# A change to a kernel

A Trainium2 kernel in Tile for eight cores. Each change is traced through the code before it is run; then its result is given, and at the end why.

## The inputs

From the reference program:

~~~python
D_MODEL = 1024
BATCH = 1
SEQ = 512
DEPTH = 1
DEC_BATCH = 1
DEC_SEQ = 1024
PAST_LEN = 128
HEAD_DIM = 128
A_Q_HEADS = 8
A_KV_HEADS = 2
A_HALF_WINDOW = 128
A_BLOCK = 128
B_GROUPS = ((128, 1), (512, 4), (2048, 16))
B_HEADS = 4
B_BLOCK = 64
D_FF = 4 * D_MODEL
ROPE_THETA = 10000.0
EPS = 1e-6
NEG = -1e30
A_Q = A_Q_HEADS * HEAD_DIM
A_KV = A_KV_HEADS * HEAD_DIM
B_W = B_HEADS * HEAD_DIM
N_B = len(B_GROUPS)
D_IN = A_Q + 2 * A_KV + 3 * N_B * B_W + 2 * D_MODEL
kernel_name = "hybrid_window_dilated_encoder"
_drawn_inputs = setup_float32
def setup_float32(seed: int = 0) -> dict:
    key = jax.random.key(0)
    ks = jax.random.split(key, 14)
    f32 = jnp.float32
    def nrm(k, shape, scale):
        return jax.random.normal(k, shape, f32) * scale
    return {
        "x_prompt": nrm(ks[0], (BATCH, SEQ, D_MODEL), 1.0),
        "x_sample": nrm(ks[1], (DEC_BATCH, DEC_SEQ, D_MODEL), 1.0),
        "w_in": nrm(ks[2], (DEPTH, D_MODEL, D_IN), D_MODEL ** -0.5),
        "sink": nrm(ks[3], (DEPTH, A_Q_HEADS), 0.5),
        "w_a": nrm(ks[4], (DEPTH, A_Q, D_MODEL), A_Q ** -0.5),
        "w_b": nrm(ks[5], (DEPTH, B_W, D_MODEL), B_W ** -0.5),
        "w_o": nrm(ks[6], (DEPTH, D_MODEL, D_MODEL), D_MODEL ** -0.5),
        "g_pre_mix": 1.0 + nrm(ks[7], (DEPTH, D_MODEL), 0.1),
        "g_post_mix": 1.0 + nrm(ks[8], (DEPTH, D_MODEL), 0.1),
        "g_pre_mlp": 1.0 + nrm(ks[9], (DEPTH, D_MODEL), 0.1),
        "g_post_mlp": 1.0 + nrm(ks[10], (DEPTH, D_MODEL), 0.1),
        "w_1": nrm(ks[11], (DEPTH, D_MODEL, D_FF), D_MODEL ** -0.5),
        "w_2": nrm(ks[12], (DEPTH, D_FF, D_MODEL), D_FF ** -0.5),
    }
def setup_float32(seed=0):
    import zlib
    import numpy as np
    out = dict(_drawn_inputs(seed))
    spreads = {}
    factors = {'sink': 8.0}
    for name, (base, spread) in spreads.items():
        noise = np.random.default_rng([zlib.crc32(name.encode()), seed]).standard_normal(out[name].shape)
        drawn = base * np.exp(spread * noise) if base else spread * noise
        out[name] = __import__('jax').numpy.asarray(drawn.astype(out[name].dtype))
    for name, factor in factors.items():
        out[name] = (out[name] * factor).astype(out[name].dtype)
    return out
def setup_inputs():
    return {k: jnp.asarray(v).astype(jnp.bfloat16) for k, v in setup_float32(0).items()}
~~~

## The kernel

This version passes the check below.

~~~python
from contextlib import ExitStack
import numpy as np
import ml_dtypes
import concourse.bass as bass
from concourse import mybir
BF = mybir.dt.bfloat16
F32 = mybir.dt.float32
ACT = mybir.ActivationFunctionType
ALU = mybir.AluOpType
AX = mybir.AxisListType
GROUPS = [list(range(8))]
EPS = 1e-6
NEG = -1e30
SQ = float(128.0 ** -0.5)
CORES = ("core_a", "core_b", "hbm")
def input_shard_spec():
    return {"x_prompt": (None, CORES, None), "x_sample": (None, CORES, None)}
def _bf(a):
    return np.ascontiguousarray(a.astype(ml_dtypes.bfloat16))
def _token_pos(r):
    a, b = np.arange(32), np.arange(64)
    return np.concatenate([64 * r + 2 * a, 64 * r + 2 * a + 1, 128 * r + 2 * b, 128 * r + 2 * b + 1])
def _tables():
    inv = np.power(10000.0, -np.arange(64, dtype=np.float32) / 64).astype(np.float32)
    t = np.zeros((8, 128, 2, 192), np.float32)
    for r in range(8):
        ang = inv[:, None] * _token_pos(r).astype(np.float32)[None, :]
        t[r, :64, 0] = t[r, 64:, 0] = np.cos(ang)
        t[r, :64, 1] = np.sin(ang)
        t[r, 64:, 1] = -np.sin(ang)
    return _bf(t)
NAT_S = np.concatenate([2 * np.arange(64), 2 * np.arange(64) + 1])
NAT_P = np.concatenate([64 * s + 2 * np.arange(32) + e for s in range(2) for e in range(2)])
MA, MB1, MB4, MB16, NM = (3, 0), (10, 6), 14, 17, 18
def _masks():
    m = np.zeros((2, 128, NM, 128), np.float32)
    def put(p, i, ok):
        m[p, :, i] = np.where(ok, 0.0, NEG)
    o = np.arange(128)
    for p in range(2):
        for seq, nat in ((0, NAT_P), (1, NAT_S)):
            for j in range(3):
                put(p, MA[seq] + j, np.abs(nat[None, :] + 128 * (j - 1) - nat[:, None]) <= 128)
            for j in range(4):
                put(p, MB1[seq] + j, np.abs(nat[None, :] + 128 * (j - 1) - (2 * o + p)[:, None]) <= 64)
        for j in range(3):
            d = o[None, :] + 128 * (j - 1) - o[:, None]
            put(p, MB4 + j, (np.abs(d) <= 128) & (d % 2 == 0))
        put(p, MB16, (o[None, :] - o[:, None]) % 8 == 0)
    return _bf(m)
def kernel(tc, ins, outs):
    nc = tc.nc
    rope_d = nc.inline_tensor(_tables(), name="c_rope")
    mask_d = nc.inline_tensor(_masks(), name="c_mask")
    id_d = nc.inline_tensor(_bf(np.eye(128)), name="c_id")
    pid = nc.partition_id()
    par = pid % 2
    whole = ExitStack()
    whole.enter_context(tc.manual_schedule(engines={mybir.EngineType.PE, mybir.EngineType.SP}))
    cp = whole.enter_context(tc.sbuf_pool(name="const", bufs=1))
    small = whole.enter_context(tc.sbuf_pool(name="small", bufs=6))
    wpool = whole.enter_context(tc.sbuf_pool(name="wpool", bufs=11))
    pp = whole.enter_context(tc.psum_pool(name="pp", bufs=2))
    phB = ExitStack()
    pb = phB.enter_context(tc.sbuf_pool(name="pb", bufs=1, side="right"))
    atp = phB.enter_context(tc.sbuf_pool(name="attn", bufs=3, side="right"))
    ph1 = ExitStack()
    p1 = ph1.enter_context(tc.sbuf_pool(name="p1", bufs=1))
    tmp = ph1.enter_context(tc.sbuf_pool(name="tmp", bufs=2))
    warm = small.tile([1, 1], F32, name="warm")
    nc.vector.memset(warm[:], 0.0)
    nc.scalar.activation(out=warm[:], in_=warm[:], func=ACT.Sqrt)
    NOWN = (64, 128)
    xo = [p1.tile([NOWN[k], 1024], BF, name=f"xo{k}") for k in range(2)]
    xv = [ins[nm][0].rearrange("(i two) d -> two i d", two=2) for nm in ("x_prompt", "x_sample")]
    def x_load(eng, k, e):
        h = NOWN[k] // 2
        eng.dma_start(out=xo[k][e * h:(e + 1) * h, :], in_=xv[k][e])
    x_load(nc.sync, 1, 0)
    x_load(nc.scalar, 1, 1)
    ident = cp.tile([128, 128], BF, name="ident")
    nc.sync.dma_start(out=ident[:], in_=id_d[:, :])
    grow = cp.tile([32, 128], BF, name="grow")
    gcols = cp.tile([128, 4, 8], F32, name="gcols")
    GAINS = ("g_pre_mix", "g_post_mix", "g_pre_mlp", "g_post_mlp")
    def g_load(eng, k):
        eng.dma_start(out=grow[8 * k:8 * k + 8, :], in_=ins[GAINS[k]][0].rearrange("(c p) -> c p", p=128))
    g_load(nc.scalar, 0)
    x_load(nc.sync, 0, 0)
    x_load(nc.sync, 0, 1)
    rope_t = cp.tile([128, 2, 192], BF, name="rope_t")
    queue = []
    SYNC = mybir.DependencyInfo(mybir.DependencyClass.Sync, mybir.DependencyReason.DATA)
    def load(out, in_):
        d = nc.sync.dma_start(out=out, in_=in_)
        if len(queue) >= 3:
            tc.add_manual_dep(d.ins, queue[-3], SYNC)
        queue.append(d.ins.name)
    def wunit(src, c, parts=2):
        t = wpool.tile([128, 4096], BF, name="wslot")
        v = t[:].rearrange("p (c n) -> p c n", c=c)
        n = v.shape[2] // parts
        for q in range(parts):
            load(v[:, :, q * n:(q + 1) * n], src[:, :, q * n:(q + 1) * n])
        return v
    w_in = ins["w_in"][0].rearrange("(c p) n -> p c n", p=128)
    win_unit = lambda col: wunit(w_in[:, :, col:col + 512], 8)
    wA = [win_unit(0)]
    nc.sync.dma_start(out=rope_t[:], in_=rope_d[bass.ds(pid, 1)].rearrange("o p k n -> (o p) k n"))
    wA += [win_unit(512 * k) for k in range(1, 3)]
    sinkb = cp.tile([128, 1], BF, name="sinkb")
    sinkf = cp.tile([128, 1], F32, name="sinkf")
    with nc.allow_non_contiguous_dma(reason="sink"):
        nc.sync.dma_start(out=sinkb[:], in_=ins["sink"][:, bass.ds(pid, 1)].to_broadcast([128, 1]))
    wB1 = [win_unit(3072 + 512 * k) for k in range(2)]
    for k in range(1, 4):
        g_load(nc.sync, k)
    mask = pb.tile([128, NM, 128], BF, name="mask")
    mask_src = mask_d[bass.ds(par, 1)].rearrange("o p j k -> (o p) j k")
    wB1.append(win_unit(3072 + 1024))
    load(mask[:, :6, :], mask_src[:, :6, :])
    eps1 = cp.tile([128, 1], F32, name="eps1")
    nc.vector.memset(eps1[:], 1024 * EPS)
    eps4 = cp.tile([128, 1], F32, name="eps4")
    nc.vector.memset(eps4[:], 4096 * EPS)
    ones = cp.tile([128, 128], BF, name="ones")
    nc.vector.memset(ones[:], 1.0)
    hTo = p1.tile([128, 8, 192], BF, name="hTo")
    hN = cp.tile([128, 8, 192], BF, name="hN")
    xTo = cp.tile([128, 8, 192], F32, name="xTo")
    rsn = cp.tile([128, 2], F32, name="rsn")
    rsd = cp.tile([128, 2], F32, name="rsd")
    rsT = cp.tile([128, 192], BF, name="rsT")
    ph0 = ExitStack()
    p0 = ph0.enter_context(tc.psum_pool(name="p0", bufs=4))
    def gains(lo, hi, pool, nm):
        pt = pool.tile([128, 4, 128], F32, name=nm)
        nc.tensor.matmul(pt[:, 0, :8 * (hi - lo)], lhsT=grow[:8 * hi] if lo == 0 else grow[:], rhs=ident[:8 * hi, 8 * lo:8 * hi], start=True, stop=True)
        nc.vector.tensor_scalar(out=gcols[:, lo:hi, :], in0=pt[:, 0, :8 * (hi - lo)].rearrange("p (k c) -> p k c", c=8),
                                scalar1=32.0, scalar2=None, op0=ALU.mult)
        if hi > 2:
            nc.vector.tensor_copy(gcols[:, 2, :], pt[:, 0, 8 * (2 - lo):8 * (3 - lo)])
    def transpose_in(k, q):
        n, o = NOWN[k], 64 * k
        pt = p0.tile([128, 4, 128], F32, name="p0")
        for kk in range(4):
            c = 4 * q + kk
            nc.tensor.matmul(pt[:, kk, :n], lhsT=xo[k][:, c * 128:(c + 1) * 128], rhs=ident[:n, :n], start=True, stop=True)
        nc.vector.tensor_tensor(out=hTo[:, 4 * q:4 * q + 4, o:o + n], in0=pt[:, :, :n],
                                in1=gcols[:, 0, 4 * q:4 * q + 4].unsqueeze(2).to_broadcast([128, 4, n]), op=ALU.mult)
        nc.scalar.copy(xTo[:, 4 * q:4 * q + 4, o:o + n], pt[:, :, :n])
    def norm_in(k):
        n = NOWN[k]
        ss = small.tile([128, 2], F32, name="ss")
        junk = tmp.tile([128, 1024], BF, name="junk", bufs=1)
        nc.scalar.activation(out=junk[:n], in_=xo[k][:], func=ACT.Square, accum_out=ss[:n, 0:1])
        nc.scalar.activation(out=ss[:n, 1:2], in_=ss[:n, 0:1], func=ACT.Sqrt, bias=eps1[:n])
        nc.vector.reciprocal(rsn[:n, k:k + 1], ss[:n, 1:2])
        nc.gpsimd.tensor_copy(rsd[:n, k:k + 1], rsn[:n, k:k + 1])
        if k == 0:
            nc.gpsimd.tensor_copy(rsd[64:128, 0:1], rsn[:64, 0:1])
        dg = small.tile([128, 128], BF, name="dg")
        nc.vector.tensor_scalar(out=dg[:n], in0=ident[:n], scalar1=rsn[:n, k:k + 1], scalar2=None, op0=ALU.mult)
        return dg
    gains(0, 1, p0, "p0")
    for q in range(2):
        transpose_in(1, q)
        transpose_in(0, q)
    dg = [norm_in(0), norm_in(1)]
    def norm_rows():
        pt = p0.tile([128, 512], F32, name="p0")
        for k in range(2):
            n, o = NOWN[k], 64 * k
            nc.tensor.matmul(pt[:, o:o + n], lhsT=ones[:n], rhs=dg[k][:n, :n], start=True, stop=True)
        nc.vector.tensor_tensor(out=rope_t[:], in0=rope_t[:], in1=pt[:, :192].unsqueeze(1).to_broadcast([128, 2, 192]), op=ALU.mult)
        nc.scalar.copy(rsT[:], pt[:, :192])
    cosb = lambda m: rope_t[:, 0:1, :].to_broadcast([128, m, 192])
    def qk_tiles(w, c0, m, scale, between=None):
        raw = tmp.tile([128, 4, 192], BF, name="raw")
        for e0 in range(0, m, 2):
            if e0:
                yield
            ps = pp.tile([128, 2, 256], F32, name="pp")
            for e in range(2):
                col = c0 + 128 * (e0 + e)
                for c in range(8):
                    nc.tensor.matmul(ps[:, e, :192], lhsT=w[:, c, col:col + 128], rhs=hTo[:, c, :], start=(c == 0), stop=(c == 7))
            if between and e0 == 2:
                between()
            nc.scalar.activation(out=raw[:, e0:e0 + 2, :], in_=ps[:, :, :192], func=ACT.Copy, scale=scale)
        t1 = tmp.tile([128, 4, 192], BF, name="t1")
        t2 = tmp.tile([128, 4, 192], BF, name="t2")
        nc.vector.tensor_tensor(out=t1[:, :m], in0=raw[:, :m], in1=cosb(m), op=ALU.mult)
        for a, b in ((0, 64), (64, 0)):
            nc.vector.tensor_tensor(out=t2[a:a + 64, :m], in0=raw[b:b + 64, :m],
                                    in1=rope_t[b:b + 64, 1:2, :].to_broadcast([64, m, 192]), op=ALU.mult)
        yield t1[:, :m], t2[:, :m]
    def whole_qk(*a, **kw):
        *_, t = qk_tiles(*a, **kw)
        return t
    def add(out, a, b):
        nc.vector.tensor_tensor(out=out, in0=a, in1=b, op=ALU.add)
    def put_all(sp, ss_, t, dup):
        m = 8 // dup
        for dst, lo, n in ((sp, 0, 64), (ss_, 64, 128)):
            a, b = (z[:, :, lo:lo + n] for z in t)
            if dup > 1:
                dst = dst.rearrange("p (m d) n -> p m d n", d=dup)
                for d in range(dup):
                    add(dst[:, :, d, :], a, b)
            else:
                add(dst, a, b)
    def put_parity(sp, ss_, t):
        for dst, lo, n in ((sp, 0, 32), (ss_, 64, 64)):
            a, b = (z[:, :, lo:lo + 2 * n].rearrange("p m (e n) -> p m e n", e=2) for z in t)
            add(dst.rearrange("p (m e) n -> p m e n", e=2), a, b)
    def v_tiles(w, c0, m, dup, vp, vs, ks=(0, 1), split=True):
        for k in ks:
            n, o, dst = NOWN[k], 64 * k, (vp, vs)[k]
            ps = pp.tile([128, 512], F32, name="pp")
            halves = [(0, m)] if k else [(0, m // 2), (m // 2, m)]
            for c in range(8):
                for h, (lo, hi) in enumerate(halves):
                    nc.tensor.matmul(ps[64 * h:64 * h + n, :(hi - lo) * 128], lhsT=hTo[:, c, o:o + n],
                                     rhs=w[:, c, c0 + lo * 128:c0 + hi * 128], start=(c == 0), stop=(c == 7))
            for h in range(2):
                ms = m // 2
                p0_, c0_ = (0, ms * 128 * h) if k else (64 * h, 0)
                dv = dst[:n, dup * ms * h:dup * ms * (h + 1)].rearrange("p (m d) n -> p m d n", d=dup)
                src = ps[p0_:p0_ + n, c0_:c0_ + ms * 128].rearrange("p (m n) -> p m n", n=128).unsqueeze(2).to_broadcast([n, ms, dup, 128])
                sc = rsd[p0_:p0_ + n, k:k + 1]
                if h and split:
                    nc.vector.tensor_scalar(out=dv, in0=src, scalar1=sc, scalar2=None, op0=ALU.mult)
                else:
                    nc.scalar.activation(out=dv, in_=src, func=ACT.Copy, scale=sc)
    def exchange(name, moves):
        with tc.collective(replica_groups=GROUPS, shared_outs=[d for d, _, _ in moves], sems=1, stream=name) as cc:
            (recv,) = cc.sems
            inc = 0
            for d, s, pat in moves:
                inc += cc.remote_dma_broadcast_einops(d, s, remote_sem=recv, rearrange=pat)
            cc.wait_inc(recv, inc, acquire=[d for d, _, _ in moves])
    PAT = "R p S f -> S p R f"
    PATD = "R p S f -> S R p f"
    def pair(pool, tag, kind, fp, fs):
        s = tmp.tile([128, 8 * 192], BF, name=f"send{kind}")
        sp = s[:, :8 * fp].rearrange("p (r n) -> p r n", r=8)
        ss_ = s[:, 8 * fp:8 * (fp + fs)].rearrange("p (r n) -> p r n", r=8)
        rp = pool.tile([128, 8, fp], BF, name=f"rp{tag}")
        rs_ = pool.tile([128, 8, fs], BF, name=f"rs{tag}")
        return sp, ss_, rp[:], rs_[:]
    def nat_bufs(pool, tag):
        vp = tmp.tile([64, 8, 128], BF, name="vp")
        vs = tmp.tile([128, 8, 128], BF, name="vs")
        rp = pool.tile([64, 8, 128], BF, name=f"rvp{tag}")
        v = pool.tile([128, 12, 128], BF, name=f"v{tag}")
        return vp, vs, rp, v
    def nat_moves(b):
        return [(b[2][:], b[0][:], PAT), (b[3][:, 4:12, :], b[1][:], PAT)]
    def nat_place(b):
        r = b[2][:].rearrange("p (t two) f -> two p t f", two=2)
        nc.gpsimd.tensor_copy(b[3][0:64, 0:4, :], r[0])
        nc.gpsimd.tensor_copy(b[3][64:128, 0:4, :], r[1])
        return b[3]
    def own_bufs(tag):
        vp = tmp.tile([64, 8, 128], BF, name="vp")
        vs = tmp.tile([128, 8, 128], BF, name="vs")
        dp = nc.dram_tensor(f"dvp{tag}", [8, 64, 128], BF)
        ds_ = nc.dram_tensor(f"dvs{tag}", [8, 128, 128], BF)
        return vp, vs, dp, ds_
    def own_moves(b):
        return [(b[2][:, :, :], b[0][:], PATD), (b[3][:, :, :], b[1][:], PATD)]
    def own_place(tag, b):
        v = pb.tile([128, 6, 128], BF, name=f"v{tag}")
        ds_ = b[3].rearrange("(t two) p f -> two p t f", two=2)
        dp = b[2].rearrange("(t four) p f -> four p t f", four=4)
        for k in range(2):
            nc.sync.dma_start(out=v[64 * k:64 * k + 64, 2:6, :], in_=ds_[k][bass.ds(par * 64, 64)])
        for k in range(4):
            nc.sync.dma_start(out=v[32 * k:32 * k + 32, 0:2, :], in_=dp[k][bass.ds(par * 32, 32)])
        return v
    qA, kA = pair(p1, "qA", "q", 64, 128), pair(p1, "kA", "k", 64, 128)
    for k in range(2):
        t = whole_qk(wA[k], 0, 4, SQ, between=(lambda: (norm_rows(), ph0.close())) if k == 0 else None)
        for dst, lo, n in ((qA[0], 0, 64), (qA[1], 64, 128)):
            add(dst[:, 4 * k:4 * k + 4, :], t[0][:, :, lo:lo + n], t[1][:, :, lo:lo + n])
    put_all(kA[0], kA[1], whole_qk(wA[2], 0, 2, 1.0), 4)
    bA = nat_bufs(p1, "A")
    v_tiles(wA[2], 256, 2, 4, bA[0], bA[1], split=False)
    def qk_moves(q, k):
        return [(q[2], q[0], PAT), (q[3], q[1], PAT), (k[2], k[0], PAT), (k[3], k[1], PAT)]
    exchange("A", qk_moves(qA, kA) + nat_moves(bA))
    nc.vector.tensor_copy(sinkf[:], sinkb[:])
    qB, kB, vB = {}, {}, {}
    def proj_B(g, ws):
        q = pair(pb, f"q{g}", "q", 32, 64)
        k = pair(pb, f"k{g}", "k", 64, 128) if g == 0 else pair(pb, f"k{g}", "k", 32, 64)
        b = nat_bufs(pb, "B0") if g == 0 else own_bufs(f"B{g}")
        gq = qk_tiles(ws[0], 0, 4, SQ)
        gk = qk_tiles(ws[1], 0, 4, 1.0)
        def q1():
            put_parity(q[0], q[1], next(gq))
        def k1():
            if g == 0:
                put_all(k[0], k[1], next(gk), 2)
            else:
                put_parity(k[0], k[1], next(gk))
        def v1():
            v_tiles(ws[2], 0, 4, 2, b[0], b[1], (1,))
            exchange(f"B{g}", qk_moves(q, k) + (nat_moves if g == 0 else own_moves)(b))
            qB[g], kB[g], vB[g] = q[2:], k[2:], b
        return [lambda: next(gq), q1, lambda: next(gk), k1, lambda: v_tiles(ws[2], 0, 4, 2, b[0], b[1], (0,)), v1]
    sB1 = proj_B(1, wB1)
    for f in sB1[:4]:
        f()
    nc.gpsimd.tensor_tensor(out=hN[:], in0=hTo[:], in1=rsT[:].unsqueeze(1).to_broadcast([128, 8, 192]), op=ALU.mult)
    gains(1, 4, pp, "pp")
    nat_place(bA)
    wB2 = [win_unit(1536 + 3072 + 512 * k) for k in range(3)]
    wB0 = [win_unit(1536 + 512 * k) for k in range(3)]
    load(mask[:, 6:, :], mask_src[:, 6:, :])
    psS = phB.enter_context(tc.psum_pool(name="psS", bufs=3))
    psT = phB.enter_context(tc.psum_pool(name="psT", bufs=2))
    psO = phB.enter_context(tc.psum_pool(name="psO", bufs=1))
    sendA = p1.tile([128, 8, 192], BF, name="sendA")
    recvA = cp.tile([128, 8, 192], BF, name="recvA")
    sendB = [pb.tile([128, 8, n], BF, name=f"sendB{n}") for n in (32, 64)]
    recvB = [cp.tile([128, 8, n], BF, name=f"recvB{n}") for n in (32, 64)]
    def att_s(runs, vt, sink, out_write):
        n = len(vt)
        nb = (n + 3) // 4
        S = [psS.tile([128, 512], F32, name="S") for _ in range(nb)]
        mx = small.tile([128, 8], F32, name="mx")
        nm = small.tile([128, 1], F32, name="nm")
        den = small.tile([128, 4], F32, name="den")
        P = atp.tile([128, 385 if n <= 3 else 1408], BF, name="P3" if n <= 3 else "P11", bufs=3 if n <= 3 else 2)
        wid = [min(512, n * 128 - 512 * b) for b in range(nb)]
        seg = 0
        for b in range(nb):
            todo = []
            for c0, m, mi, kap, qap in runs:
                lo, hi = max(c0, 4 * b), min(c0 + m, 4 * b + 4)
                if lo < hi:
                    cols = slice((lo - 4 * b) * 128, (hi - 4 * b) * 128)
                    nc.tensor.matmul(S[b][:, cols], lhsT=qap, rhs=kap[:, (lo - c0) * 128:(hi - c0) * 128], start=True, stop=True, skip_group_check=True)
                    mk = mask[:, mi:mi + 1, :].to_broadcast([128, hi - lo, 128]) if mi == MB16 else mask[:, mi + lo - c0:mi + hi - c0, :]
                    todo.append((S[b][:, cols].rearrange("p (j k) -> p j k", k=128), mk))
            for sv, mk in todo:
                nc.vector.tensor_tensor_reduce(out=sv, in0=sv, in1=mk, scale=1.0,
                                               scalar=sinkf[:, 0:1] if sink else -3e38, op0=ALU.add, op1=ALU.max, accum_out=mx[:, seg:seg + 1])
                seg += 1
        if sink:
            nc.vector.tensor_copy(S[0][:, wid[0]:wid[0] + 1], sinkf[:])
            wid[0] += 1
        nc.vector.tensor_reduce(out=nm[:], in_=mx[:, :seg], axis=AX.X, op=ALU.max, negate=True)
        for b in range(nb):
            nc.scalar.activation(out=P[:, 512 * b:512 * b + wid[b]], in_=S[b][:, :wid[b]], func=ACT.Exp, bias=nm[:, 0:1], accum_out=den[:, b:b + 1])
        nd = nb
        return dict(n=n, P=P, den=den, nd=nd, vt=vt, out_write=out_write)
    def att_t(st):
        n, P = st["n"], st["P"]
        ds_ = small.tile([128, 1], F32, name="ds")
        nc.vector.tensor_reduce(out=ds_[:], in_=st["den"][:, :st["nd"]], axis=AX.X, op=ALU.add)
        st["rd"] = rd = small.tile([128, 1], F32, name="rd")
        nc.vector.reciprocal(rd[:], ds_[:])
        st["PT"] = PT = atp.tile([128, 3 if n <= 3 else 11, 128], BF, name="PT3" if n <= 3 else "PT11", bufs=3 if n <= 3 else 2)
        step_ = n if n <= 3 else (n + 1) // 2
        for b0 in range(0, n, step_):
            m = min(step_, n - b0)
            pt = psT.tile([128, 8, 128], BF, name="pt")
            for k in range(m):
                nc.tensor.transpose(pt[:, k, :], P[:, (b0 + k) * 128:(b0 + k + 1) * 128], ident[:])
            (nc.vector.tensor_copy if b0 == 0 and n > 3 else nc.scalar.copy)(PT[:, b0:b0 + m, :], pt[:, :m, :])
    def att_v(st):
        n = st["n"]
        o = psO.tile([128, 512], F32, name="o")[:, :128]
        for k in range(n):
            nc.tensor.matmul(o, lhsT=st["PT"][:, k, :], rhs=st["vt"][k], start=(k == 0), stop=(k == n - 1))
        st["ob"] = ob = atp.tile([128, 128], BF, name="ob")
        nc.vector.tensor_scalar(out=ob[:], in0=o, scalar1=st["rd"][:, 0:1], scalar2=None, op0=ALU.mult)
    def att_o(st):
        oT = psT.tile([128, 8, 128], BF, name="pt")[:, 0, :]
        nc.tensor.transpose(oT, st["ob"][:], ident[:])
        st["out_write"](oT)
    flat = lambda t: t.rearrange("p r f -> p (r f)")
    def attn_A(seq, i):
        NB, nb0 = ((4, 0), (8, 4))[seq]
        q, k = flat(qA[2 + seq]), flat(kA[2 + seq])
        js = [j for j in range(i - 1, i + 2) if 0 <= j < NB]
        run = (0, len(js), MA[seq] + js[0] - (i - 1), k[:, js[0] * 128:(js[-1] + 1) * 128], q[:, i * 128:(i + 1) * 128])
        def wr(oT):
            if seq == 0:
                nc.scalar.copy(sendA[:, 2 * i:2 * i + 2, 0:64], oT.rearrange("p (d c) -> p d c", d=2))
            else:
                nc.scalar.copy(sendA[:, i, 64:192], oT)
        return att_s([run], [bA[3][:, nb0 + j, :] for j in js], True, wr)
    def attn_B(seq, i):
        NB, NT, nb0, ot0 = ((4, 2, 0, 0), (8, 4, 4, 2))[seq]
        js = [j for j in range(2 * i - 1, 2 * i + 3) if 0 <= j < NB]
        ts_ = [t for t in range(i - 1, i + 2) if 0 <= t < NT]
        n1, n4 = len(js), len(ts_)
        qs = slice(i * 128, (i + 1) * 128)
        q = [flat(qB[g][seq])[:, qs] for g in range(3)]
        k = [flat(kB[g][seq]) for g in range(3)]
        runs = [(0, n1, MB1[seq] + js[0] - (2 * i - 1), k[0][:, js[0] * 128:(js[-1] + 1) * 128], q[0]),
                (n1, n4, MB4 + ts_[0] - (i - 1), k[1][:, ts_[0] * 128:(ts_[-1] + 1) * 128], q[1]),
                (n1 + n4, NT, MB16, k[2], q[2])]
        vt = [vB[0][3][:, nb0 + j, :] for j in js] + [vB[1][:, ot0 + t, :] for t in ts_] + [vB[2][:, ot0 + t, :] for t in range(NT)]
        def wr(oT):
            if seq == 0:
                nc.scalar.copy(sendB[0][:, 4 * i:4 * i + 4, :], oT.rearrange("p (d c) -> p d c", d=4))
            else:
                nc.scalar.copy(sendB[1][:, 2 * i:2 * i + 2, :], oT.rearrange("p (d c) -> p d c", d=2))
        return att_s(runs, vt, False, wr)
    sB2, sB0 = proj_B(2, wB2), proj_B(0, wB0)
    blocksA = [lambda i=i: attn_A(0, i) for i in range(4)] + [lambda i=i: attn_A(1, i) for i in range(8)]
    sg = [cp.tile([128, 8, 192], BF, name=f"sg{k}") for k in range(2)]
    wg = []
    more_g = lambda: wg.append(win_unit(6144 + 512 * len(wg)))
    def gate(k, m2, lo=0, hi=192):
        ps = pp.tile([128, 2, 256], F32, name="pp")
        for e in range(2):
            m = 2 * m2 + e
            for c in range(8):
                nc.tensor.matmul(ps[:, e, lo:hi], lhsT=wg[k][:, c, m * 128:(m + 1) * 128], rhs=hN[:, c, lo:hi], start=(c == 0), stop=(c == 7))
        m0 = 4 * (k % 2) + 2 * m2
        nc.scalar.activation(out=sg[k // 2][:, m0:m0 + 2, lo:hi], in_=ps[:, :, lo:hi], func=ACT.Tanh, scale=0.5)
    G = [lambda g=g: gate(g // 2, g % 2) for g in range(8)]
    def place(g):
        vB[g] = own_place(f"B{g}", vB[g])
    fill = {2: [sB2[0], more_g], 3: [sB2[1]], 4: [sB2[2], more_g], 5: [sB2[3], sB2[4], lambda: place(1), more_g],
            6: [sB2[5]], 7: [sB0[0], sB0[1], more_g], 8: [sB0[2]], 9: [sB0[3], lambda: place(2)], 10: sB0[4:],
            11: [G[0]], 12: [G[1]], 13: [G[2]], 14: [G[3]]}
    for f in sB1[4:]:
        f()
    st = {}
    for i in range(len(blocksA) + 4):
        if i < len(blocksA):
            st[i] = blocksA[i]()
        for f in fill.get(i, []):
            f()
        for d, f in ((2, att_t), (3, att_v), (4, att_o)):
            if 0 <= i - d < len(blocksA):
                f(st[i - d])
    exchange("oA", [(recvA[:], sendA[:], PAT)])
    ph1.close()
    nat_place(vB[0])
    ph2 = ExitStack()
    p2 = ph2.enter_context(tc.sbuf_pool(name="p2", bufs=1, reuse_waits="tile"))
    t2p = ph2.enter_context(tc.sbuf_pool(name="t2p", bufs=2, reuse_waits="tile"))
    half = lambda nm, k: ins[nm][0].rearrange("(c p) n -> p c n", p=128)[:, :, 512 * k:512 * k + 512]
    wa = [wunit(half("w_a", k), 8) for k in range(2)]
    wb = wunit(ins["w_b"][0].rearrange("(c p) n -> p c n", p=128), 4)
    wo = [wunit(half("w_o", k), 8) for k in range(2)]
    w1 = [wunit(half("w_1", k), 8) for k in range(2)]
    more_w1 = lambda: w1.append(wunit(half("w_1", len(w1)), 8))
    bank = [lambda: pp.tile([128, 512], F32, name="pp")] * 2
    mixin = p2.tile([128, 8, 192], BF, name="mixin")
    ya = p2.tile([128, 8, 192], BF, name="ya")
    def step_a(part, m0=0):
        lo, n = ((0, 64), (64, 128))[part]
        per = 512 // n
        ps = bank[0]().rearrange("p (m n) -> p m n", n=n)
        for m in range(per):
            for c in range(8):
                col = (m0 + m) % 4 * 128
                nc.tensor.matmul(ps[:, m, :], lhsT=wa[(m0 + m) // 4][:, c, col:col + 128], rhs=recvA[:, c, lo:lo + n], start=(c == 0), stop=(c == 7))
        nc.vector.scalar_tensor_tensor(out=ya[:, m0:m0 + per, lo:lo + n], in0=sg[0][:, m0:m0 + per, lo:lo + n], scalar=1.0,
                                       in1=ps, op0=ALU.add, op1=ALU.mult)
    def step_b(part):
        r = recvB[min(part, 1)][:].rearrange("p (h e) c -> p h e c", e=2)
        ps = bank[0]().rearrange("p (m n) -> p m n", n=64)
        for m in range(8):
            for c in range(4):
                nc.tensor.matmul(ps[:, m, :], lhsT=wb[:, c, m * 128:(m + 1) * 128], rhs=r[:, c, part - 1] if part else r[:, c],
                                 start=(c == 0), stop=(c == 3))
        lo = 64 * part
        yb = t2p.tile([128, 8, 64], F32, name="yb", bufs=1)
        nc.vector.scalar_tensor_tensor(out=yb[:], in0=sg[1][:, :, lo:lo + 64], scalar=1.0, in1=ps, op0=ALU.add, op1=ALU.mult)
        nc.vector.tensor_tensor(out=mixin[:, :, lo:lo + 64], in0=yb[:], in1=ya[:, :, lo:lo + 64], op=ALU.add)
    def mm_part(lhs_of, src, nk, m0, per, part):
        ps = bank[0]().rearrange("p (m n) -> p m n", n=64)
        for e in range(per):
            for c in range(nk):
                nc.tensor.matmul(ps[:, e, :], lhsT=lhs_of(c, m0 + e), rhs=src[:, c, 64 * part:64 * part + 64], start=(c == 0), stop=(c == nk - 1))
        return ps[:, :per, :]
    def rstd(sq, eps):
        ssp = bank[1]()
        for c in range(8):
            nc.tensor.matmul(ssp[:, :64], lhsT=ones[:], rhs=sq[:, c, :], start=(c == 0), stop=(c == 7))
        sd = t2p.tile([128, 64], F32, name="sd2")
        nc.scalar.activation(out=sd[:], in_=ssp[:, :64], func=ACT.Sqrt, bias=eps[:])
        rs = t2p.tile([128, 1, 64], F32, name="rs2")
        nc.vector.reciprocal(rs[:, 0, :], sd[:])
        return rs[:].to_broadcast([128, 8, 64])
    def gcol(k, m0, m):
        return gcols[:, k, m0:m0 + m].unsqueeze(2).to_broadcast([128, m, 64])
    tt = nc.vector.tensor_tensor
    x2 = p2.tile([128, 8, 192], F32, name="x2")
    h2 = p2.tile([128, 8, 192], BF, name="h2")
    u = p2.tile([128, 32, 192], BF, name="u")
    sq2 = p2.tile([128, 8, 192], BF, name="sq2")
    cols = lambda part: slice(64 * part, 64 * part + 64)
    def mixer(part):
        sq = t2p.tile([128, 8, 64], BF, name="sq")
        mix = t2p.tile([128, 8, 64], F32, name="mix")
        v = mm_part(lambda c, m: wo[m // 4][:, c, (m % 4) * 128:(m % 4 + 1) * 128], mixin, 8, 0, 8, part)
        nc.scalar.activation(out=sq[:], in_=v, func=ACT.Square)
        tt(out=mix[:], in0=v, in1=gcol(1, 0, 8), op=ALU.mult)
        yield
        rs = rstd(sq, eps4)
        tt(out=mix[:], in0=mix[:], in1=rs, op=ALU.mult)
        tt(out=x2[:, :, cols(part)], in0=mix[:], in1=xTo[:, :, cols(part)], op=ALU.add)
        tt(out=h2[:, :, cols(part)], in0=x2[:, :, cols(part)], in1=gcol(2, 0, 8), op=ALU.mult)
        nc.scalar.activation(out=sq2[:, :, cols(part)], in_=x2[:, :, cols(part)], func=ACT.Square)
    def ffn1(part):
        for m0 in range(0, 32, 8):
            v = mm_part(lambda c, m: w1[m // 4][:, c, (m % 4) * 128:(m % 4 + 1) * 128], h2, 8, m0, 8, part)
            r = t2p.tile([128, 8, 64], BF, name="r")
            nc.scalar.activation(out=r[:], in_=v, func=ACT.Relu)
            tt(out=u[:, m0:m0 + 8, cols(part)], in0=r[:], in1=r[:], op=ALU.mult)
            yield
    def finish(part):
        last = part == 2
        sq = t2p.tile([128, 8, 64], BF, name="sq")
        yg = t2p.tile([128, 8, 64], BF, name="yg")
        yn = pyn.tile([64, 8, 128], BF, name="yn")
        ss = bank[1]()
        if last:
            xh = t2p.tile([128, 8, 64], BF, name="xh", bufs=1)
            xl = t2p.tile([128, 8, 64], BF, name="xl", bufs=1)
            xn = t2p.tile([64, 1024], F32, name="xn", bufs=1)
            et = small.tile([128, 1], F32, name="et")
        def prep():
            nc.scalar.copy(xh[:], x2[:, :, cols(part)])
            tt(out=xl[:], in0=x2[:, :, cols(part)], in1=xh[:], op=ALU.subtract)
        def residual():
            for q in range(2):
                pt = bank[0]()
                for c in range(4):
                    o = pt[:64, c * 128:(c + 1) * 128]
                    nc.tensor.matmul(o, lhsT=xh[:, 4 * q + c, :], rhs=ident[:], start=True, stop=False)
                    nc.tensor.matmul(o, lhsT=xl[:, 4 * q + c, :], rhs=ident[:], start=False, stop=True)
                nc.scalar.copy(xn[:, 512 * q:512 * q + 512], pt[:64, :])
            for c in range(8):
                nc.tensor.matmul(ss[:64, 1:2], lhsT=sq2[:, c, cols(part)], rhs=ones[:, 0:1], start=(c == 0), stop=(c == 7))
            e2 = small.tile([128, 1], F32, name="e2")
            nc.vector.tensor_scalar(out=e2[:64], in0=ss[:64, 1:2], scalar1=1024 * EPS, scalar2=None, op0=ALU.add)
            nc.vector.tensor_scalar(out=et[:64], in0=e2[:64], scalar1=e2[:64, 0:1], scalar2=EPS / 1024, op0=ALU.mult, op1=ALU.mult)
        def evac2(v, m0, per):
            nc.scalar.activation(out=sq[:, m0:m0 + per, :], in_=v, func=ACT.Square)
            tt(out=yg[:, m0:m0 + per, :], in0=v, in1=gcol(3, m0, per), op=ALU.mult)
        def back(c0, c1):
            for c in range(c0, c1):
                nc.tensor.transpose(yn[:, c, :], yg[:, c, :], ident[:])
        if part == 0:
            ps = pp.tile([128, 512], F32, name="pp").rearrange("p (m n) -> p m n", n=64)
            for c in range(32):
                for m in range(8):
                    nc.tensor.matmul(ps[:, m, :], lhsT=w2[c // 4][:, c % 4, m * 128:(m + 1) * 128], rhs=u[:, c, cols(part)],
                                     start=(c == 0 and m == 0), stop=(c == 31), skip_group_check=True)
                if c % 4 == 3:
                    if c == 31:
                        evac2(ps, 0, 8)
                    yield
        else:
            for m0 in range(0, 8, 2):
                if last and m0 == 4:
                    prep()
                if last and m0 == 6:
                    residual()
                    back(0, 4)
                v = mm_part(lambda c, m: w2[c // 4][:, c % 4, m * 128:(m + 1) * 128], u, 32, m0, 2, part)
                evac2(v, m0, 2)
                yield
        mine = t2p.tile([64, 1024], BF, name="mine")
        if last:
            for c in range(8):
                nc.tensor.matmul(ss[:64, 0:1], lhsT=sq[:, c, :], rhs=ones[:, 0:1], start=(c == 0), stop=(c == 7))
            back(4, 8)
            sd = small.tile([128, 1], F32, name="sd3")
            nc.scalar.activation(out=sd[:64], in_=ss[:64, 0:1], func=ACT.Sqrt, bias=et[:64])
            rs = small.tile([128, 1], F32, name="rs3")
            nc.vector.reciprocal(rs[:64], sd[:64])
        else:
            for k, src in ((0, sq[:]), (1, sq2[:, :, cols(part)])):
                for c in range(8):
                    nc.tensor.matmul(ss[:, 64 * k:64 * k + 64], lhsT=ones[:], rhs=src[:, c, :], start=(c == 0), stop=(c == 7))
            e2 = t2p.tile([128, 64], F32, name="e2b")
            nc.vector.tensor_scalar(out=e2[:], in0=ss[:, 64:128], scalar1=1024 * EPS, scalar2=None, op0=ALU.add)
            nc.vector.scalar_tensor_tensor(out=e2[:], in0=e2[:], scalar=EPS / 1024, in1=e2[:], op0=ALU.mult, op1=ALU.mult)
            tt(out=e2[:], in0=ss[:, :64], in1=e2[:], op=ALU.add)
            nc.scalar.activation(out=e2[:], in_=e2[:], func=ACT.Sqrt)
            rs = t2p.tile([128, 1, 64], F32, name="rs2")
            nc.vector.reciprocal(rs[:, 0, :], e2[:])
            z = t2p.tile([128, 8, 64], F32, name="mix")
            tt(out=z[:], in0=yg[:], in1=rs[:].to_broadcast([128, 8, 64]), op=ALU.mult)
            yg = t2p.tile([128, 8, 64], BF, name="yg")
            tt(out=yg[:], in0=z[:], in1=x2[:, :, cols(part)], op=ALU.add)
            yield
            back(0, 8)
        v = outs[min(part, 1)][0].rearrange("(r i two) d -> two i r d", r=8, two=2)
        for q in range(2):
            f = slice(512 * q, 512 * q + 512)
            y = yn[:, 4 * q:4 * q + 4, :].rearrange("p c n -> p (c n)")
            if last:
                nc.vector.scalar_tensor_tensor(out=mine[:, f], in0=y, scalar=rs[:64, 0:1], in1=xn[:, f], op0=ALU.mult, op1=ALU.add)
            else:
                nc.scalar.copy(mine[:, f], y)
            t = wpool.tile([128, 4096], BF, name="wslot")
            every = t[:64].rearrange("p (r f) -> p r f", r=8)
            with tc.collective(replica_groups=GROUPS, shared_outs=[every], sems=1, stream=f"out{part}{q}") as cc:
                (recv,) = cc.sems
                inc = cc.remote_dma_broadcast_einops(every, mine[:, f], remote_sem=recv, repeat="R p f -> S p R f")
                cc.wait_inc(recv, inc, acquire=[every])
            if part == 0:
                for e in range(2):
                    nc.sync.dma_start(out=v[e][:, :, f], in_=every[32 * e:32 * e + 32])
            else:
                nc.sync.dma_start(out=v[part - 1][:, :, f], in_=every)
    def step(g):
        return next(g, None)
    mx_ = [mixer(p) for p in range(3)]
    f1 = [ffn1(p) for p in range(3)]
    fin = [finish(p) for p in range(3)]
    more2 = lambda: (more_w1(), more_w1())
    S = {("p", i): (lambda i=i: attn_B(0, i)) for i in range(2)}
    S.update({("s", i): (lambda i=i: attn_B(1, i)) for i in range(4)})
    st = {}
    def first(*b):
        st[b] = S[b]()
    T, V, O = (lambda *b: att_t(st[b])), (lambda *b: att_v(st[b])), (lambda *b: att_o(st[b]))
    M = lambda p: step(mx_[p])
    GP = [lambda m=m: gate(3, m, 0, 64) for m in range(2)]
    GS = [lambda m=m: gate(3, m, 64, 192) for m in range(2)]
    first("p", 0), G[4]()
    first("p", 1), T("p", 0), G[5](), V("p", 0), more_w1(), more_w1()
    first("s", 0), T("p", 1), O("p", 0), GP[0](), V("p", 1), GP[1](), O("p", 1), more_w1()
    exchange("oBp", [(recvB[0][:], sendB[0][:], PAT)])
    first("s", 1), T("s", 0), step_a(0), V("s", 0)
    first("s", 2), T("s", 1), O("s", 0), GS[0](), V("s", 1), GS[1](), more_w1()
    first("s", 3), T("s", 2), O("s", 1), step_b(0), V("s", 2), step_a(1, 0), M(0)
    tc.keep_in_program_order(nc.scalar.activation(out=warm[:], in_=warm[:], func=ACT.Sqrt))
    T("s", 3), O("s", 2), M(0), V("s", 3), step_a(1, 4), more_w1(), more_w1(), O("s", 3)
    exchange("oBs", [(recvB[1][:], sendB[1][:], PAT)])
    phB.close()
    w2p = ph2.enter_context(tc.sbuf_pool(name="w2p", bufs=1, side="right", reuse_waits="tile"))
    pm = ph2.enter_context(tc.psum_pool(name="pm", bufs=3, reuse_waits="tile"))
    pn = ph2.enter_context(tc.psum_pool(name="pn", bufs=1, reuse_waits="tile"))
    pyn = ph2.enter_context(tc.psum_pool(name="pyn", bufs=2, reuse_waits="tile"))
    bank = [lambda: pm.tile([128, 512], F32, name="pm"), lambda: pn.tile([128, 512], F32, name="pn")]
    w2_src = ins["w_2"][0].rearrange("(c p) n -> p c n", p=128)
    w2 = []
    for k in range(5):
        t = w2p.tile([128, 4, 1024], BF, name=f"w2_{k}")
        load(t[:], w2_src[:, 4 * k:4 * k + 4, :])
        w2.append(t)
    for it in (f1[0], f1[0], 1, 2, mx_[1], mx_[2], mx_[1], f1[0], mx_[2], f1[0]):
        if isinstance(it, int):
            step_b(it)
        else:
            step(it)
    for k in (1, 2):
        for _ in f1[k]:
            pass
    for k in range(5, 8):
        w2.append(wunit(w2_src[:, 4 * k:4 * k + 4, :], 4))
    for _ in range(8):
        step(fin[0])
    for k in (1, 2):
        for i in range(4):
            step(fin[k])
            if i in (0, 2):
                step(fin[k - 1])
    step(fin[2])
    ph2.close()
    whole.close()
~~~

## The check

Each version is built for the chip and then run in the instruction-level simulator with its race detector on. The run must end, and the outputs must be finite and agree with the reference within bounds. A version can fail by a data race, a semaphore race, a deadlock, NaN or inf, wrong values, a read of memory that it has not written, or a refusal by the build. The simulator fills memory that was never written with NaN and refuses most reads of bytes that still belong to an earlier tile. Tile gives a tile its slot at its first write; tiles of one tag take their slots in the order in which the code first writes them, while other ready work may be reordered; a deadlock over slots is found when the kernel is built.

## Change 1, to the kernel above

~~~diff
--- before.py
+++ after.py
@@ -2,7 +2,7 @@
 import numpy as np
 import ml_dtypes
 import concourse.bass as bass
-from concourse import mybir
+from concourse import libnrt, mybir
 BF = mybir.dt.bfloat16
 F32 = mybir.dt.float32
 ACT = mybir.ActivationFunctionType
@@ -520,6 +520,8 @@
             nc.scalar.activation(out=r[:], in_=v, func=ACT.Relu)
             tt(out=u[:, m0:m0 + 8, cols(part)], in0=r[:], in1=r[:], op=ALU.mult)
             yield
+    def landing():
+        return [wpool.tile([128, 4096], BF, name="wslot")[:64].rearrange("p (r f) -> p r f", r=8) for _ in range(2)]
     def finish(part):
         last = part == 2
         sq = t2p.tile([128, 8, 64], BF, name="sq")
@@ -531,6 +533,9 @@
             xl = t2p.tile([128, 8, 64], BF, name="xl", bufs=1)
             xn = t2p.tile([64, 1024], F32, name="xn", bufs=1)
             et = small.tile([128, 1], F32, name="et")
+            every = landing()
+            for ev in every:
+                nc.vector.memset(ev, 0.0)
         def prep():
             nc.scalar.copy(xh[:], x2[:, :, cols(part)])
             tt(out=xl[:], in0=x2[:, :, cols(part)], in1=xh[:], op=ALU.subtract)
@@ -599,25 +604,42 @@
             tt(out=yg[:], in0=z[:], in1=x2[:, :, cols(part)], op=ALU.add)
             yield
             back(0, 8)
-        v = outs[min(part, 1)][0].rearrange("(r i two) d -> two i r d", r=8, two=2)
-        for q in range(2):
-            f = slice(512 * q, 512 * q + 512)
+        fs = [slice(512 * q, 512 * q + 512) for q in range(2)]
+        if not last:
+            every = landing()
+        for q, f in enumerate(fs):
             y = yn[:, 4 * q:4 * q + 4, :].rearrange("p c n -> p (c n)")
             if last:
                 nc.vector.scalar_tensor_tensor(out=mine[:, f], in0=y, scalar=rs[:64, 0:1], in1=xn[:, f], op0=ALU.mult, op1=ALU.add)
             else:
                 nc.scalar.copy(mine[:, f], y)
-            t = wpool.tile([128, 4096], BF, name="wslot")
-            every = t[:64].rearrange("p (r f) -> p r f", r=8)
-            with tc.collective(replica_groups=GROUPS, shared_outs=[every], sems=1, stream=f"out{part}{q}") as cc:
-                (recv,) = cc.sems
-                inc = cc.remote_dma_broadcast_einops(every, mine[:, f], remote_sem=recv, repeat="R p f -> S p R f")
-                cc.wait_inc(recv, inc, acquire=[every])
+        if last:
+            to_root(every, [mine[:, f] for f in fs], f"out{part}")
+        else:
+            for q, f in enumerate(fs):
+                with tc.collective(replica_groups=GROUPS, shared_outs=[every[q]], sems=1, stream=f"out{part}{q}") as cc:
+                    (recv,) = cc.sems
+                    inc = cc.remote_dma_broadcast_einops(every[q], mine[:, f], remote_sem=recv, repeat="R p f -> S p R f")
+                    cc.wait_inc(recv, inc, acquire=[every[q]])
+        v = outs[min(part, 1)][0].rearrange("(r i two) d -> two i r d", r=8, two=2)
+        for q, f in enumerate(fs):
             if part == 0:
                 for e in range(2):
-                    nc.sync.dma_start(out=v[e][:, :, f], in_=every[32 * e:32 * e + 32])
+                    nc.sync.dma_start(out=v[e][:, :, f], in_=every[q][32 * e:32 * e + 32])
             else:
-                nc.sync.dma_start(out=v[part - 1][:, :, f], in_=every)
+                nc.sync.dma_start(out=v[part - 1][:, :, f], in_=every[q])
+    def to_root(every, mine, name):
+        with tc.collective(replica_groups=GROUPS, shared_outs=every, sems=len(mine), stream=name) as cc:
+            for arm in tc.SwitchCoreId([mybir.EngineType.Pool], n=128):
+                r = arm.logical % 8
+                cores = [libnrt.logical_to_physical_core_id(arm.logical - r + k) for k in range(8)]
+                root = libnrt.PhysicalAddress.from_phys(cores[0])
+                masks = [libnrt.get_dma_mask_from_physical(c, cores[0]) for c in cores]
+                for q in range(len(mine)):
+                    cc.remote_dma(every[q][:, r, :], mine[q], remote_sem=cc.sems[q], pid=root.pnc, routing_id=root.rid, dma_engine_mask=masks[r])
+                if r == 0:
+                    for q in range(len(mine)):
+                        cc.wait_inc(cc.sems[q], sum(bin(m).count("1") for m in masks), acquire=[every[q]])
     def step(g):
         return next(g, None)
     mx_ = [mixer(p) for p in range(3)]
~~~

### Trace

1. The diff, in order.
 - Import: adds `libnrt`.
 - `landing()`: two `wslot` tiles as views of shape [64, 8, 512] bf16.
 - `finish(2)` start: calls `landing()` and writes both views with `nc.vector.memset(ev, 0.0)`.
 - `finish` tail: parts 0 and 1 call `landing()`, write both halves of `mine`, then run two broadcasts. Part 2 calls `to_root`.
 - Stores: `every` becomes `every[q]`.
 - `to_root`: one collective with two semaphores, `SwitchCoreId` arms on Pool, a `remote_dma` in each arm, and `wait_inc` only under `if r == 0`.

2. Names and scope. `to_root` is defined after `finish`, but `finish` is a generator whose body runs only after both exist. `every` is assigned at the start for part 2 and under `if not last` otherwise, so each path has it before use. `fs` has two slices, 0:512 and 512:1024. This closes.

3. Slots of `wslot`, with `bufs=11`. Does the earlier `landing()` of part 2 ask for a slot that cannot become free?
 - The last eleven weight units are `w1[0..7]` and `w2[5..7]`.
 - `fin[0]` gets eight steps in its own loop, its ninth at k=1, i=0 and its tenth at k=1, i=2. The tenth takes two landing tiles.
 - `fin[2]` starts at k=2, i=0 and takes two more, first written by the memsets.
 - `fin[1]` has made four steps by then. Its fifth comes at k=2, i=0 and its sixth at k=2, i=2, which takes the last two.
 - That makes six landing tiles in all, as in the loop that is removed. They can take the slots of six `w1` units, whose last readers are the `ffn1` matmuls. All of those are issued before the first `step(fin[0])` of the eight-step loop.
 Only the order changes, with part 2's tiles ahead of part 1's, and no first write waits on a later one. There is no cycle.

4. The memset as an operand. The Vector engine writes SBUF, 64 partitions from partition 0, 8 x 512 = 4096 bf16 elements. That is the full 8192 bytes of the slot on those partitions, and it is legal. Its neighbours on the Vector engine are the `tt` multiplies of `evac2`, which touch other tiles. Could a remote write reach the root's slot before its memset? The tile is named in `shared_outs=every`, and a collective's ready signals are what peers wait for. The memset is an earlier access of the same tile, so the tracked dependency covers it. This closes on the tile's access history.

5. Parts 0 and 1. Both `nc.scalar.copy(mine[:, f], y)` now precede both collectives. For q=0, `mine[:, 0:512]` is written from `yn[:, 0:4]`. For q=1, `mine[:, 512:1024]` is written from `yn[:, 4:8]`. `every[0]` and `every[1]` are separate tiles with separate streams, `out00` and `out01` for part 0. The waits moved with their collectives and the stores follow them. Nothing is lost.

6. `to_root` shapes. `every[q][:, r, :]` is [64, 512] and `mine[q]` is [64, 512]. Core r fills column r, the column that `v` reads as `r` in `"(r i two) d -> two i r d"`. Eight senders at r = 0, 3 and 7 write columns 0, 3 and 7, which are disjoint. Both halves of `mine` are written by `scalar_tensor_tensor` before the call, from `yn`, `xn` and `rs`.

7. Semaphore count. Can the root's wait pass early? Each sender r uses `dma_engine_mask=masks[r]` and increments `cc.sems[q]` on the root. The root waits for the sum of the set bits of all eight masks, its own included. The Trainium skill's DMA page says each participating engine posts a +1 after its data, and only the full count means all data landed. If the mask fixes the engines that post, the full count equals that sum. Each q has its own semaphore, so increments of one half cannot meet the wait of the other. The lines show no early pass. How the builder treats a mask is not printed.

8. Which core receives what? On core 0, arm r=0 sends to itself and waits, and afterwards all eight columns of `every[0]` and `every[1]` are filled. On core 3, arm r=3 computes `root` from `cores[0]`, so its `remote_dma` goes to core 0. No arm that these eight cores run names any other destination. Core 3's own landing tiles therefore receive no remote write and keep the memset's zeros.

9. Do the non-root cores hang or read unwritten bytes? They have no `wait_inc`, so nothing waits on a semaphore that stays at 0. The store reads bytes that the memset wrote, hence 0.0 rather than NaN. Neither a deadlock nor an unwritten read follows.

10. What do those stores put out? `nc.sync.dma_start(out=v[part - 1][:, :, f], in_=every[q])` stands outside the arms and runs on every core. With part = 2, `v` comes from `outs[1]` and `v[1]` is its odd tokens. The view holds 64 x 8 = 512 tokens by 512 features per half, so the two halves cover all 512 odd sample tokens by 1024 features.
 - On core 0 these are the computed values.
 - On cores 1 to 7 they are zeros.
 The removed lines used `remote_dma_broadcast_einops` with `repeat="R p f -> S p R f"`, which gave every core all eight columns. Part 0 and part 1 still do so. Thus seven cores end with half of `outs[1]` at zero.

11. Is that met by the check? The kernel has `input_shard_spec` but prints no output sharding, and every core receives a full-sized `outs`. A comparison that covers each core's copy finds zeros against values of order one. A comparison of core 0 alone finds correct data. The line that would decide this is left out. The check requires the outputs to agree with the reference, and the code as printed makes them disagree on seven cores on every schedule.

12. Weighing. Slots, memset order, shapes and semaphore sums close, apart from the builder's treatment of arms and masks. The remaining fault is certain in the data: finite zeros in the odd sample tokens on the non-root cores. It becomes a failure if their copies are compared. The forecast is wrong values, with a real chance of passing if only the root's output is read.

Verdict before the run: it gives wrong values (chance of passing: 45 in 100).

### Result

The version passed the check.

## Why change 1 passed

A near version read memory that it had not written, or went out of bounds:

~~~text
concourse.bass_interp.WorkerFailure: Worker process crashed during simulation: 2 (exit code 1), 3 (exit code 1), 4 (exit code 1), 5 (exit code 1), 6 (exit code 1), 7 (exit code 1), 8 (exit code 1)
Worker 2 raised RuntimeError: Attempt to read data for sbuf tensor wslot_4116 (id: 346) accessed memory that's potentially conflicting with
- wslot_1535 (line 100, id: 251)
(The other workers' errors are in this exception's `raised`, and on stderr.)
~~~

From that version to this one:

~~~diff
--- before.py
+++ after.py
@@ -521,4 +521,6 @@
             tt(out=u[:, m0:m0 + 8, cols(part)], in0=r[:], in1=r[:], op=ALU.mult)
             yield
+    def landing():
+        return [wpool.tile([128, 4096], BF, name="wslot")[:64].rearrange("p (r f) -> p r f", r=8) for _ in range(2)]
     def finish(part):
         last = part == 2
@@ -532,4 +534,7 @@
             xn = t2p.tile([64, 1024], F32, name="xn", bufs=1)
             et = small.tile([128, 1], F32, name="et")
+            every = landing()
+            for ev in every:
+                nc.vector.memset(ev, 0.0)
         def prep():
             nc.scalar.copy(xh[:], x2[:, :, cols(part)])
@@ -601,5 +606,6 @@
             back(0, 8)
         fs = [slice(512 * q, 512 * q + 512) for q in range(2)]
-        every = [wpool.tile([128, 4096], BF, name="wslot")[:64].rearrange("p (r f) -> p r f", r=8) for _ in fs]
+        if not last:
+            every = landing()
         for q, f in enumerate(fs):
             y = yn[:, 4 * q:4 * q + 4, :].rearrange("p c n -> p (c n)")
~~~

The easiest place to break is a non-root core's store `in_=every[q]`. Every `cc.remote_dma` in `to_root` goes to `cores[0]`, so on the other seven cores no data lands in part 2's two tiles. What gives them contents there is `nc.vector.memset(ev, 0.0)`.

The near version lacks that line. Its store met bytes still held by `wslot_1535`, an earlier tile of the tag (likely a weight unit), and workers 2 to 8 failed. Worker 1, likely the root, is not in the list. The deciding rule is the check's own: it refuses most reads of bytes that still belong to an earlier tile, and this store's was one of them.

On the root the memset must come before the peers' data. The tile is in `shared_outs=every`, and the ready signals hold the peers until then. The store waits for the count because `acquire=[every[q]]` names its tile. The arms announce different totals. A store after the join waits for the largest of them, and the join pads the seven other cores up to it, so their stores do not hang.

The seven cores store zeros into the odd sample tokens. The pass means that those copies did not decide the comparison. Likely the root's output is the one read, but no printed line says so.

On a chip. No chip run of this version is shown, and a pass in the simulator leaves that open.

The trace in hindsight. Step 11 went wrong. It says "the line that would decide this is left out" and then concludes that the code "makes them disagree on seven cores on every schedule", and step 12 turned that into a forecast of wrong values. The zeros of step 10 are real. That every core's copy is compared was assumed. The printed code pointed the other way: the function is called `to_root`, only `r == 0` declares a count, and part 2 clears its landing tiles with zeros before a store that all cores run.

Step 9 rightly found that the memset prevents the unwritten read, but its reason against a hang is false: the non-root cores have no `wait_inc`, yet it does not follow that "nothing waits". Their store stands after the join and so waits for the largest count over the arms, and it is the padding that frees it. Step 8's "sends to itself and waits" is also loose: `wait_inc` executes nothing by default, and the root's later store waits. Step 3's slot count stands.

To carry over. When a broadcast becomes a gather to one core, check that every core which still runs the store but receives no data has written the landing tile itself. Do not forecast wrong values from the other cores' copies unless a printed line shows that they are compared.
